# A change to a kernel

A Trainium2 kernel in Tile. Each change is traced through the code before it is run; then its result is given, and at the end why.

## The inputs

From the reference program:

~~~python
D_MODEL = 1024
BATCH = 1
SEQ = 1024
DEPTH = 1
CHUNK = 64
P_DIM = 256
SB_HEAD_DIM = 64
SB_WIDTH = 3 * D_MODEL // 8
SB_HEADS = SB_WIDTH // SB_HEAD_DIM
SB_QBLOCK = 128
ML_HEADS = 4
ML_WIDTH = 3 * D_MODEL // 8
ML_HEAD_DIM = ML_WIDTH // ML_HEADS
CONV_K = 4
SGU_WIDTH = D_MODEL - SB_WIDTH - ML_WIDTH
SGU_GROUPS = 4
SGU_GROUP_DIM = SGU_WIDTH // SGU_GROUPS
SGU_BLOCK = 128
IN_SPLITS = (SB_WIDTH, SB_WIDTH, SB_WIDTH, ML_WIDTH, ML_WIDTH, ML_WIDTH, ML_WIDTH, ML_HEADS, ML_HEADS, SGU_WIDTH, SGU_WIDTH)
N_IN = 3 * SB_WIDTH + 4 * ML_WIDTH + 2 * ML_HEADS + 2 * SGU_WIDTH
N_GROUPS = 4
EXPERTS_PER_GROUP = 8
N_EXPERTS = N_GROUPS * EXPERTS_PER_GROUP
TOP_K = 2
D_EXPERT = D_MODEL // 4
MOE_BLOCK = 512
EPS = 1e-6
kernel_name = "hymba_style_sb_mlstm_gmlp_hmoe_ple"
F32 = jnp.float32
~~~

The reference program's inputs, by name, type and shape:

~~~text
x: float32 [1, 1024, 1024]
p: float32 [1, 1, 1024, 256]
norm1_g: float32 [1, 1024]
w_in: float32 [1, 1024, 3208]
conv_w: float32 [1, 4, 768]
conv_b: float32 [1, 768]
igate_b: float32 [1, 4]
fgate_b: float32 [1, 4]
mnorm_g: float32 [1, 384]
sb_out_g: float32 [1, 384]
sgu_ln_g: float32 [1, 256]
sgu_ln_b: float32 [1, 256]
sgu_w: float32 [1, 4, 128, 128]
sgu_b: float32 [1, 4, 128]
sgu_out_g: float32 [1, 256]
w_out: float32 [1, 1024, 1024]
norm2_g: float32 [1, 1024]
router_gw: float32 [1, 1024, 4]
router_gb: float32 [1, 4]
router_ew: float32 [1, 1024, 32]
router_eb: float32 [1, 32]
w_gate: float32 [1, 32, 1024, 256]
w_up: float32 [1, 32, 1024, 256]
w_down: float32 [1, 32, 256, 1024]
ple_norm_g: float32 [1, 1024]
ple_gate_w: float32 [1, 1024, 1024]
ple_proj_w: float32 [1, 256, 1024]
final_g: float32 [1024]
~~~

## The kernel

This version passes the check below. Parts that the changes do not touch are left out, as marked.

~~~python
import math
from contextlib import ExitStack
import concourse.bass as bass
import concourse.tile as tile
from concourse import mybir
from concourse.bass import ds
from concourse.masks import make_identity
from concourse._compat import with_exitstack
F32 = mybir.dt.float32
F16 = mybir.dt.float16
I32 = mybir.dt.int32
AF = mybir.ActivationFunctionType
OP = mybir.AluOpType
AX = mybir.AxisListType
PSUM = bass.MemoryType.PSUM
DRAM = bass.MemoryType.DRAM
P = 128
S = 1024
D = 1024
NT = S // P
KT = D // P
EPS = 1e-6
SW = 64.0
ISW = 1.0 / SW
# ... lines 25 to 27 left out
HM = 4
DM = 96
WM = HM * DM
WU = 256
NG = 4
# ... lines 33 to 35 left out
NE = 32
EPG = 8
DE = 256
# ... lines 39 to 41 left out
NB = WM + 8
NWST = 6
FOUR = {mybir.EngineType.PE, mybir.EngineType.Activation, mybir.EngineType.DVE, mybir.EngineType.Pool}
@with_exitstack
def hybrid_kernel(ctx, tc, x, p, norm1_g, w_in, conv_w, conv_b, igate_b, fgate_b, mnorm_g, sb_out_g,
                  sgu_ln_g, sgu_ln_b, sgu_w, sgu_b, sgu_out_g, w_out, norm2_g,
                  router_gw, router_gb, router_ew, router_eb, w_gate, w_up, w_down,
                  ple_norm_g, ple_gate_w, ple_proj_w, final_g, out, dbg=None, stop=99):
    nc = tc.nc
    dbg = dbg or {}
    def pool(c, name, bufs=1, side="left", space=None):
        kw = {"space": space} if space is not None else {"side": side, "reuse_waits": "tile"}
        return c.enter_context(tc.tile_pool(name=name, bufs=bufs, **kw))
    const = pool(ctx, "const")
    dram = pool(ctx, "dram", space=DRAM)
    ps = pool(ctx, "ps", 1, space=PSUM)
    small = pool(ctx, "small", 4)
    jk = const.tile([P, D], F16, name="jk")
    turn = {}
    def bank(which, name, dt=F32, n=512):
        i = turn.get(which, 0)
        turn[which] = i + 1
        b = which[i % len(which)]
        return ps.tile([P, n], dt, tag="b" + b, name=name)
    def tap(name, view, src):
        if name in dbg:
            nc.sync.dma_start(view(dbg[name]), src)
    def rows(src, n):
        return bass.AP(tensor=src.tensor, offset=src.offset, ap=[[0, P], [1, n]])
    def rsq(ms, n, cnt, name, tag):
        a = small.tile([P, n], F32, name=name + "a", tag=tag + "a")
        nc.vector.tensor_scalar(a, ms, 1.0 / cnt, EPS, op0=OP.mult, op1=OP.add)
# ... lines 74 to 76 left out
    def rnorm(src, n, name, tag):
        ms = small.tile([P, 1], F32, name=name, tag=tag + "m")
        nc.scalar.activation(jk[:, :n], src, AF.Square, accum_out=ms)
        return rsq(ms, 1, n, name, tag)
    def split(hi, lo, src, scale):
        nc.scalar.activation(hi, src, AF.Copy, scale=scale)
        nc.vector.scalar_tensor_tensor(lo, src, scale, hi, op0=OP.mult, op1=OP.subtract)
    def mm3(o, a, w, first, last):
        nc.tensor.matmul(o, a[0], w[0], start=first, stop=False)
        nc.tensor.matmul(o, a[0], w[1], start=False, stop=False)
        nc.tensor.matmul(o, a[1], w[0], start=False, stop=last)
    nc.scalar.preload_act_table_set("natural_log_exp_and_others")
    nhalf = const.tile([P, 8], F32, name="nhalf")
    nc.vector.memset(nhalf, -0.5)
    ident = const.tile([P, P], F32, name="ident")
    make_identity(nc, ident)
    identh = const.tile([P, P], F16, name="identh")
    nc.vector.tensor_copy(identh, ident)
    negm = const.tile([P, P], F16, name="negm")
    nc.vector.memset(negm, 0.0)
    nc.gpsimd.affine_select(negm, negm, pattern=[[-1, P]], compare_op=OP.is_gt, fill=-60000.0,
                            base=0, channel_multiplier=1)
    wmask = const.tile([P, P], F32, name="wmask")
    nc.vector.memset(wmask, 0.0)
    nc.gpsimd.affine_select(wmask, wmask, pattern=[[1, P]], compare_op=OP.is_ge, fill=-1e30,
                            base=0, channel_multiplier=-1)
    tri = const.tile([P, P], F16, name="tri")
    nc.vector.memset(tri, 1.0)
    nc.gpsimd.affine_select(tri, tri, pattern=[[1, P]], compare_op=OP.is_gt, fill=0.0,
                            base=0, channel_multiplier=-1)
    ones = const.tile([P, P], F16, name="ones")
    nc.vector.memset(ones, 1.0)
    one1 = const.tile([P, 1], F32, name="one1")
    nc.vector.memset(one1, 1.0)
    gy = const.tile([P, D], F32, name="gy")
    COLS = const.tile([P, 4, NT, HM], F32, name="COLS")
    gates = const.tile([P, 2, NT, HM], F32, name="gates")
    vec = const.tile([P, 64], F32, name="vec")
    zqk = dram.tile([2 * WM, S], F32, name="zqk")
    zvb = dram.tile([S, HM * (DM + 1)], F32, name="zvb")
    zob = dram.tile([S, WM], F32, name="zob")
    zyc = dram.tile([S, WU], F32, name="zyc")
    mxd = dram.tile([NT * HM, P], F32, name="mxd")
# ... lines 120 to 126 stand in the diff
    hp = pool(cL, "hT")
    hTh = hp.tile([P, KT, S], F16, name="hTh")
    hTl = hp.tile([P, KT, S], F16, name="hTl")
    wp = pool(cL, "wp", 2)
    ev = pool(cL, "ev", 2)
    def load_w(name, cols):
        n = sum(c[1] for c in cols)
        wh = wp.tile([P, KT, NB], F16, name=name + "h", tag="wh")
        wl = wp.tile([P, KT, NB], F16, name=name + "l", tag="wl")
        parts = []
        for k0 in range(0, KT, 2):
            st = wp.tile([P, 2, NB], F32, name=f"{name}s{k0}", tag="wst", bufs=3)
            o = 0
            for c0, cn in cols:
                nc.sync.dma_start(st[:, :, o:o + cn],
                                  w_in[0, k0 * P:(k0 + 2) * P, c0:c0 + cn].rearrange("(k q) n -> q k n", q=P))
                o += cn
            parts.append((wh[:, k0:k0 + 2, :n], wl[:, k0:k0 + 2, :n], st[:, :, :n]))
        return wh, wl, parts
    def split_w(W):
        lo = lambda h, l, st: nc.vector.scalar_tensor_tensor(l, st, SW, h, op0=OP.mult, op1=OP.subtract)
        for n, (h, l, st) in enumerate(W[2]):
            if n:
                lo(*W[2][n - 1])
            nc.scalar.activation(h, st, AF.Copy, scale=SW)
            yield
        lo(*W[2][-1])
    def proj(name, m, n, ops, halves=True):
        pz = bank("012", name)
        for k in range(KT):
            a, w = ops(k)
            mm3(pz[:m, :n], a, w, k == 0, k == KT - 1)
            if halves and k == KT // 2 - 1:
                yield None
        yield pz
    def projT(name, W, c0, m, half):
        sl = slice(half * 512, half * 512 + 512)
        return proj(name, m, 512, lambda k: ([w[:, k, c0:c0 + m] for w in W[:2]], (hTh[:, k, sl], hTl[:, k, sl])))
    def projN(name, W, n, t, halves=True):
        sl = slice(t * P, t * P + P)
        return proj(name, P, n, lambda k: ((hTh[:, k, sl], hTl[:, k, sl]), [w[:, k, :n] for w in W[:2]]), halves)
    cR = ExitStack()
    yap = pool(cR, "yap", 1, "right")
    ya = yap.tile([P, NT, WA], F32, name="ya")
    cA = ExitStack()
    vp = pool(cA, "vp", 1, "right")
    V = vp.tile([P, NT, HA, 2, DA], F16, name="V")
    lgb = vp.tile([P, 2, WU], F32, name="lgb")
    swT = vp.tile([P, NG, P], F32, name="swT")
    uv = vp.tile([P, NT, 2, WU], F32, name="uv")
    qkp = pool(cA, "qkp", 2, "right")
    def qk_out(QK, qp, kp, half):
        QH, QL, KS = QK
        A, B = slice(0, 64), slice(64, 128)
        sl = slice(half * 512, half * 512 + 512)
        if qp is not None:
            for q, R in ((0, A), (1, B)):
                nc.scalar.activation(QH[R, q, sl], qp[R], AF.Copy, scale=ISW)
            for q, R in ((0, A), (1, B)):
                nc.vector.scalar_tensor_tensor(QL[R, q, sl], qp[R], ISW, QH[R, q, sl], op0=OP.mult, op1=OP.subtract)
            yield
            for T in (QH, QL):
                nc.sync.dma_start(T[B, 0, sl], T[A, 0, sl])
                nc.sync.dma_start(T[A, 1, sl], T[B, 1, sl])
        else:
            for q, R in ((0, A), (1, B)):
                nc.scalar.activation(KS[R, q, sl], kp[R], AF.Copy, scale=ISW)
            for q, R, O in ((0, A, B), (1, B, A)):
                nc.vector.scalar_tensor_tensor(KS[O, q, sl], kp[R], ISW, KS[R, q, sl],
                                               op0=OP.mult, op1=OP.subtract)
    def proj_qk(j, W, QK, *halves):
        for half in halves:
            yield projT(f"pq{j}{half}", W, 0, P, half), lambda pz: qk_out(QK, pz, None, half)
            yield projT(f"pk{j}{half}", W, P, P, half), lambda pz: qk_out(QK, None, pz, half)
    def qk_tiles(j):
        return [qkp.tile([P, 2, S], F16, name=f"{n}{j}", tag=n) for n in ("QH", "QL", "KS")]
    QKS = [qk_tiles(0)]
    with ExitStack() as cx:
        xp = pool(cx, "xp", 3, "right")
        g1 = xp.tile([P, D], F32, name="g1", bufs=1)
        vrow = xp.tile([64, P], F32, name="vrow", bufs=1)
        nc.vector.memset(vrow, 0.0)
        for t in range(NT):
            sl = slice(t * P, t * P + P)
            xt = xp.tile([P, D], F32, name=f"x{t}", tag="x")
            nc.sync.dma_start(xt, x[0, sl, :])
            if t == 0:
                nc.scalar.dma_start(g1, rows(norm1_g, D))
# ... lines 215 to 221 left out
            r = rnorm(xt, D, f"r1_{t}", "n1")
            nc.vector.scalar_tensor_tensor(xt, xt, r, g1, op0=OP.mult, op1=OP.mult)
            for k0 in (0, 4):
                pt = bank("56", f"pt{t}{k0}")
                for k in range(4):
                    nc.tensor.transpose(pt[:, k * P:(k + 1) * P], xt[:, (k0 + k) * P:(k0 + k + 1) * P], ident)
                split(hTh[:, k0:k0 + 4, sl], hTl[:, k0:k0 + 4, sl], pt.rearrange("p (k t) -> p k t", t=P), 1.0)
            *_, pz = projN(f"pv{t}", WV, WA, t)
            src = pz[:, :WA].rearrange("p (h d) -> p h d", d=DA)
            split(V[:, t, :, 0, :], V[:, t, :, 1, :], src, ISW)
# ... lines 232 to 236 left out
        nc.scalar.dma_start(vrow[8:16], ple_norm_g[0].rearrange("(k c) -> k c", c=P))
# ... lines 238 to 240 left out
        for src, o, n in ((sb_out_g, 0, WA), (mnorm_g, WA, WM), (sgu_out_g, WA + WM, WU)):
            nc.gpsimd.dma_start(gy[:, o:o + n], rows(src, n))
        pv = bank("56", "pvec")
        nc.tensor.transpose(pv[:, :64], vrow, ident[:64, :64])
        nc.vector.tensor_copy(vec, pv[:, :64])
        nc.gpsimd.dma_start(lgb[:, 0], rows(sgu_ln_g, WU))
        nc.gpsimd.dma_start(lgb[:, 1], rows(sgu_ln_b, WU))
        sw = xp.tile([P, NG, P], F32, name="sw", bufs=1)
        nc.sync.dma_start(sw, sgu_w[0].rearrange("g t s -> t g s"))
        nc.vector.memset(sw[0:64, :, 64:128], 0.0)
        pt = bank("56", "psw")
        for g in range(NG):
            nc.tensor.transpose(pt[:, g * P:(g + 1) * P], sw[:, g, :], ident)
        nc.vector.tensor_copy(swT, pt.rearrange("p (g t) -> p g t", t=P))
    at = pool(cA, "at", 2, "right")
    u2 = pool(cA, "u2", 2, "right")
    side = []
    fresh = []
    def advance():
        for g in list(side):
            if next(g, side) is side:
                side.remove(g)
    def sgu(i):
        u, vt = uv[:, i, 0], uv[:, i, 1].rearrange("p (g d) -> p g d", g=NG)
        st = u2.tile([P, NG, 6], F32, name=f"st{i}", tag="st")
        mv = u2.tile([P, NG, 2], F32, name=f"mv{i}", tag="mv")
        for g in range(NG):
            nc.vector.bn_stats(st[:, g], vt[:, g])
            nc.vector.bn_aggr(mv[:, g], st[:, g])
# ... lines 270 to 276 left out
        nc.gpsimd.tensor_tensor(vf, vf, lgb[:, 1], op=OP.add)
        yield
        pm = bank("012", f"pm{i}")
# ... lines 280 to 283 left out
        for g in range(NG):
            gs = slice(g * 64, g * 64 + 64)
            nc.vector.scalar_tensor_tensor(yc[:, gs], pm[:, gs], vec[:, 46 + g:47 + g], u[:, gs],
                                           op0=OP.add, op1=OP.mult)
        yield
        r = rnorm(yc, WU, f"ru{i}", "su")
# ... lines 290 to 292 left out
        tap("y", lambda d: d[i * P:(i + 1) * P, WA + WM:], yc)
    def uv_out(pz, a, t):
        nc.scalar.activation(uv[:, t, a], pz[:, :WU], AF.Copy, scale=ISW)
        yield
        if a and t == NT - 1:
            nc.scalar.activation(uv, uv, AF.Gelu_apprx_tanh)
            nc.scalar.preload_act_table_set("natural_log_exp_and_others")
            side.append(sgu_all())
    def proj_uv(a, W):
        for t in range(NT):
            yield projN(f"puv{a}{t}", W, WU, t, False), lambda pz: uv_out(pz, a, t)
    def sgu_all():
        live = []
        for n in range(2 * NT + 8):
            if n % 2 == 0 and n < 2 * NT:
                live.append(sgu(n // 2))
            for g in list(live):
                if next(g, side) is side:
                    live.remove(g)
            yield
    def ob_out(pz, t):
        zr = ev.tile([P, HM * (DM + 1)], F32, name=f"zob{t}", tag="zr", bufs=3)[:, :WM]
        nc.vector.tensor_scalar(gates[:, :, t], pz[:, WM:WM + 8].rearrange("p (q h) -> p q h", q=2), ISW, None, op0=OP.mult)
        nc.vector.tensor_scalar(zr, pz[:, :WM], -ISW, ZCLAMP, op0=OP.mult, op1=OP.min)
# ... lines 317 to 319 left out
        nc.scalar.activation(zr, zr, AF.Exp, scale=-1.0)
# ... lines 321 to 359 left out
        nc.scalar.activation(sg, sg, AF.Exp, scale=-1.0)
# ... lines 361 to 378 left out
        pt = bank("012", "grt")
# ... lines 380 to 394 left out
        pt = bank("012", "gre")
# ... lines 396 to 398 left out
        be = mi[:, HM + R:2 * R + HM]
# ... lines 400 to 404 left out
        pt = bank("012", "grm")
# ... lines 406 to 416 left out
        nc.scalar.activation(e3, m0, AF.Exp, scale=-1.0, bias=gb[:, 2:3])
        yield
        pt = bank("012", "grc")
# ... lines 420 to 423 left out
    class Step:
        def __init__(self, h, i):
            self.h, self.i, self.n = h, i, (i + 1) * P
# ... lines 427 to 456 left out
        def turned(self):
            h, i = self.h, self.i
            self.t = []
            for s0 in range(0, i + 1, 4):
                m = min(4, i + 1 - s0)
                pt = bank("56", f"at{h}{i}{s0}")
                for b in range(m):
                    nc.tensor.transpose(pt[:, b * P:(b + 1) * P], self.zc[:, (s0 + b) * P:(s0 + b + 1) * P], ident)
                self.t.append((m, pt))
# ... lines 466 to 482 left out
        def finish(self):
            h, i = self.h, self.i
            nc.vector.tensor_reduce(ya[:, i, h * DA:(h + 1) * DA], self.pa.rearrange("p l d -> p d l"),
                                    axis=AX.X, op=OP.add)
            if h == HA - 1:
                side.append(self.norm())
        def norm(self):
            i = self.i
            r = rnorm(ya[:, i], WA, f"ra{i}", "na")
            yield
            nc.vector.scalar_tensor_tensor(ya[:, i], ya[:, i], r, gy[:, 0:WA], op0=OP.mult, op1=OP.mult)
            tap("y", lambda d: d[i * P:(i + 1) * P, 0:WA], ya[:, i])
    def projections():
# ... lines 496 to 507 left out
        def run(groups, first):
            for g, (mms, then) in enumerate(groups):
                for pz in mms:
                    if pz is not None:
                        fresh.append(then(pz))
                    yield
                if g == first:
                    sp.append(split_w(nxt))
                    side.append(sp[0])
            for g in sp:
                for _ in g:
                    pass
            sp.clear()
# ... lines 521 to 527 left out
    with tc.manual_schedule(engines=FOUR):
# ... lines 529 to 563 left out
    wst = pool(ctx, "wst", NWST)
# ... lines 565 to 578 left out
    class Rows:
        def __init__(self, c):
            self.c, self.sl = c, slice(c * P, c * P + P)
        def load_m(self):
            c, sl = self.c, self.sl
# ... lines 584 to 592 left out
        def load_o(self):
            t, sl = self.c, self.sl
            self.yc = o2.tile([P, WU], F32, name=f"ycl{t}", tag="ycl")
            nc.sync.dma_start(self.yc, zyc[sl, :])
            self.xt = o2.tile([P, D], F32, name=f"xr{t}", tag="xr")
            nc.sync.dma_start(self.xt, x[0, sl, :])
        def decay(self):
# ... lines 600 to 619 left out
        def reads(self):
# ... lines 621 to 625 left out
            if c:
# ... lines 627 to 630 left out
                nc.vector.tensor_tensor(nd, nd, v97(pn), op=OP.add)
# ... lines 632 to 640 left out
            tap("hb_raw", lambda d: d[self.sl, :].rearrange("q (h d) -> q h d", d=DM), self.hh)
            self.sq = m2.tile([P, HM, DM], F32, name=f"jkm{c}", tag="jkm")
            nc.gpsimd.tensor_tensor(self.sq, self.hh, self.hh, op=OP.mult)
        def state(self):
            c = self.c
            if c == NT - 1:
                return
            pc = bank("3", f"pcs{c}")
# ... lines 649 to 653 left out
            else:
                for h in range(HM):
                    nc.vector.scalar_tensor_tensor(Cst[:, h], Cst[:, h], DC[:, c, h:h + 1], pc[:DM, h * 97:(h + 1) * 97],
                                                   op0=OP.mult, op1=OP.add)
        def gated(self):
            c, hh = self.c, self.hh
            ms = small.tile([P, HM], F32, name=f"msm{c}", tag="ms4")
            nc.vector.tensor_reduce(ms, self.sq, axis=AX.X, op=OP.add)
# ... lines 662 to 666 left out
            tap("y", lambda d: d[self.sl, WA:WA + WM], hf)
        def turned(self):
            t = self.c
            self.yT = o2.tile([P, 2, KT, P], F16, name=f"yT{t}", tag="yT")
            pts = []
            for a, y in enumerate((ya[:, t], self.yb)):
                pt = bank("67", f"yt{t}{a}")
                for b in range(3):
                    nc.tensor.transpose(pt[:, b * P:(b + 1) * P], y[:, b * P:(b + 1) * P], ident)
                nc.tensor.transpose(pt[:, 3 * P:], self.yc[:, a * P:(a + 1) * P], ident)
                pts.append(pt.rearrange("p (k t) -> p k t", t=P))
            for a, pt in enumerate(pts):
                split(self.yT[:, 0, 4 * a:4 * a + 4], self.yT[:, 1, 4 * a:4 * a + 4], pt, 1.0)
        def out_mm(self, nh):
            ns = slice(nh * 512, nh * 512 + 512)
            self.po = bank("01", f"po{self.c}{nh}")
            for j, k in enumerate(KMAP):
                mm3(self.po, (self.yT[:, 0, j], self.yT[:, 1, j]), (woh[:, k, ns], wol[:, k, ns]), j == 0, j == KT - 1)
        def residual(self, nh):
            t = self.c
            if nh == 0:
                self.h2 = o2.tile([P, D], F32, name=f"h2{t}", tag="h2")
            ns = slice(nh * 512, nh * 512 + 512)
            nc.vector.scalar_tensor_tensor(self.h2[:, ns], self.po, ISW, self.xt[:, ns], op0=OP.mult, op1=OP.add)
            if nh:
                nc.sync.dma_start(h2s[self.sl, :], self.h2)
                tap("h2", lambda d: d[self.sl, :], self.h2)
                self.r = rnorm(self.h2, D, f"ro{t}", "no")
        def normed(self):
            t = self.c
            nc.vector.scalar_tensor_tensor(self.xt, self.h2, self.r, g2, op0=OP.mult, op1=OP.mult)
            self.hl = o2.tile([P, 2, D], F16, name=f"hl{t}", tag="hl")
            nc.scalar.activation(self.hl[:, 0], self.xt, AF.Copy)
            eng = nc.vector if t == NT - 1 else nc.gpsimd
            eng.tensor_tensor(self.hl[:, 1], self.xt, self.hl[:, 0], op=OP.subtract)
            nc.sync.dma_start(hn2s[self.sl, :], self.hl.rearrange("p a n -> p (a n)"))
        def hidden(self):
            t = self.c
            self.hT = o2.tile([P, 2, KT, P], F16, name=f"h2T{t}", tag="h2T")
            for a in range(2):
                pt = bank("67", f"h2t{t}{a}", F16, 1024)
                for k in range(KT):
                    nc.tensor.transpose(pt[:, k * P:(k + 1) * P], self.hl[:, a, k * P:(k + 1) * P], identh)
                (nc.vector.tensor_copy if a else nc.scalar.copy)(self.hT[:, a], pt.rearrange("p (k t) -> p k t", t=P))
        def logits(self):
            t = self.c
            pr = bank("2", f"pr{t}")[:, :72].rearrange("p (a n) -> p a n", a=2)
            for k in range(KT):
                nc.tensor.matmul(pr.rearrange("p a n -> p (a n)"), self.hT[:, 0, k], wr[:, k].rearrange("p a n -> p (a n)"),
                                 start=(k == 0), stop=False)
                nc.tensor.matmul(pr[:, 0, :], self.hT[:, 1, k], wr[:, k, 0], start=False, stop=(k == KT - 1))
            ls = small.tile([P, 36], F32, name=f"ls{t}", tag="ls")
            nc.vector.tensor_reduce(ls, pr.rearrange("p a n -> p n a"), axis=AX.X, op=OP.add)
            lt = small.tile([P, 36], F32, name=f"lt{t}", tag="lt")
            nc.vector.scalar_tensor_tensor(lt, ls, ISW, rb, op0=OP.mult, op1=OP.add)
            tap("lg", lambda d: d[self.sl, :], lt)
# ... lines 723 to 725 left out
            nc.vector.tensor_reduce(gm, gl, axis=AX.X, op=OP.max)
# ... lines 727 to 733 left out
            nc.vector.tensor_reduce(top, eq, axis=AX.X, op=OP.max)
            nc.vector.tensor_scalar(eq, eq, top, -1e30, op0=OP.is_lt, op1=OP.mult)
            em = sm(NE, "em")
            nc.vector.tensor_tensor(em.rearrange("p (g e) -> p g e", e=EPG), el.rearrange("p (g e) -> p g e", e=EPG),
                                    eq.unsqueeze(2).to_broadcast([P, 4, EPG]), op=OP.add)
# ... lines 739 to 747 left out
            self.M = [sm(NE, "M1"), sm(NE, "M2")]
            for k in range(2):
                nc.vector.tensor_scalar(self.M[k], ei, xf[:, k:k + 1], None, op0=OP.is_equal)
            self.Mh = sm(NE, "Mh", F16)
            nc.vector.tensor_tensor(self.Mh, self.M[0], self.M[1], op=OP.add)
            dn = sm(1, "den")
            nc.vector.scalar_tensor_tensor(dn, dx, 1.0, gs, op0=OP.add, op1=OP.mult)
            nc.vector.reciprocal(dn, dn)
            nc.vector.tensor_scalar(vf32[:, t, 0, 2:3], dn, ISW, None, op0=OP.mult)
            nc.vector.scalar_tensor_tensor(vf32[:, t, 1, 2:3], dx, ISW, dn, op0=OP.mult, op1=OP.mult)
        def slots(self):
            t, sm, M = self.c, self.sm, self.M
            pp_ = bank("2", f"ppos{t}")[:, :NE]
            nc.tensor.matmul(pp_, tri, self.Mh, start=True, stop=False)
            nc.tensor.matmul(pp_, ones, Macc, start=False, stop=True)
            nc.vector.tensor_tensor(Macc, Macc, self.Mh, op=OP.add)
            slot = sm(NE, "slot")
            nc.vector.scalar_tensor_tensor(slot, pp_, float(NE), ei, op0=OP.mult, op1=OP.add)
# ... lines 766 to 769 left out
            for k in range(2):
                nc.gpsimd.tensor_copy(si[:, k:k + 1], sf[:, k:k + 1])
                s_ = nc.gpsimd.indirect_dma_start(
                    out=tab, out_offset=bass.IndirectOffsetOnAxis(ap=si[:, k:k + 1], axis=0),
                    in_=vals[:, t, k, :], in_offset=None)
                for o in sc:
                    tc.declare_no_dep(s_.ins, o.ins, reason="distinct rows")
                sc.append(s_)
    KMAP = (0, 1, 2, 6, 3, 4, 5, 7)
    T = [Rows(c) for c in range(NT)]
    nc.sync.dma_start(DC, bass.AP(tensor=dcd.tensor, offset=dcd.offset, ap=[[0, DM], [1, HM * NT]]).rearrange("p (s h) -> p s h", h=HM))
    T[0].load_m()
    T[1].load_m()
    with tc.tile_pool(name="wos", bufs=2, side="right", reuse_waits="tile") as wos:
        for k0 in range(0, KT, 2):
            st = wos.tile([P, 2, D], F32, name=f"wos{k0}", tag="wos")
            nc.sync.dma_start(st, w_out[0, k0 * P:(k0 + 2) * P, :].rearrange("(k q) n -> q k n", q=P))
            split(woh[:, k0:k0 + 2], wol[:, k0:k0 + 2], st, SW)
        nc.gpsimd.dma_start(g2, rows(norm2_g, D))
        wrs = wos.tile([P, KT, 36], F32, name="wrs", bufs=1)
        nc.sync.dma_start(wrs[:, :, 0:4], router_gw[0].rearrange("(k q) n -> q k n", q=P))
        nc.sync.dma_start(wrs[:, :, 4:36], router_ew[0].rearrange("(k q) n -> q k n", q=P))
        split(wr[:, :, 0], wr[:, :, 1], wrs, SW)
        nc.gpsimd.dma_start(rb[:, 0:4], rows(router_gb, 4))
        nc.gpsimd.dma_start(rb[:, 4:36], rows(router_eb, 32))
        fill = wos.tile([P, NE * S // P // 4, 4], I32, name="fill", bufs=1)
        nc.gpsimd.memset(fill, 0)
        nc.gpsimd.memset(fill[:, :, 0:2], BIG)
        for a in range(4):
            nc.gpsimd.dma_start(tab.rearrange("(a q r) c -> a q r c", q=P, a=4)[a], fill)
    wi = op_.tile([P, 4], F32, name="wi")
    nc.gpsimd.iota(wi, pattern=[[-1, 4]], base=4, channel_multiplier=0, allow_small_or_imprecise_dtypes=True)
    ei = op_.tile([P, NE], F32, name="ei")
    nc.gpsimd.iota(ei, pattern=[[1, NE]], base=0, channel_multiplier=0, allow_small_or_imprecise_dtypes=True)
    vals = op_.tile([P, NT, 2, 4], I32, name="vals")
    for k in range(2):
        nc.gpsimd.iota(vals[:, :, k, 0], pattern=[[P, NT]], base=0, channel_multiplier=1)
        nc.gpsimd.iota(vals[:, :, k, 1], pattern=[[P, NT]], base=k * S, channel_multiplier=1)
    nc.gpsimd.memset(vals[:, :, :, 3:4], 0)
    vf32 = vals.bitcast(F32)
    Macc = op_.tile([P, NE], F16, name="Macc")
    nc.vector.memset(Macc, 0.0)
    sc = []
    o2 = pool(cM, "o2", 2, "right")
    T[0].load_o()
    T[1].load_o()
    def load_e(e, wg, wu, wd):
        g = []
        for a, w in enumerate((wg, wu)):
            st = wst.tile([P, KT, DE], F32, name=f"gst{e}{a}", tag="wst")
            nc.sync.dma_start(st, w.rearrange("(k q) n -> q k n", q=P))
            g.append(st)
        st = wst.tile([P, 2, D], F32, name=f"dst{e}", tag="wst")
        nc.sync.dma_start(st, wd.rearrange("(k q) n -> q k n", q=P))
        return g, st
    def at_(c, f, *a):
        if 0 <= c < NT:
            getattr(T[c], f)(*a)
    with tc.manual_schedule(engines=FOUR):
        at_(0, "decay")
        for s in range(NT + 5):
            at_(s, "scores")
            at_(s - 3, "residual", 1)
            at_(s - 4, "hidden")
            at_(s - 2, "out_mm", 0)
            at_(s - 3, "normed")
            at_(s - 5, "slots")
            at_(s, "reads")
            at_(s - 2, "residual", 0)
            at_(s - 2, "out_mm", 1)
            at_(s, "state")
            at_(s, "gated")
            at_(s - 4, "logits")
            at_(s + 1, "decay")
            at_(s - 1, "turned")
            at_(s + 2, "load_m")
            at_(s + 2, "load_o")
    cnt = const.tile([1, NE], F32, name="cnt")
    mxi = const.tile([1, 1], I32, name="mxi")
    cnti = const.tile([1, NE], I32, name="cnti")
    pcn = bank("2", "pcn")[:, :NE]
    nc.tensor.matmul(pcn, ones, Macc, start=True, stop=True)
    nc.vector.tensor_copy(cnt, pcn[0:1])
    mxc = const.tile([1, 1], F32, name="mxc")
    nc.vector.tensor_reduce(mxc, cnt, axis=AX.X, op=OP.max)
    nc.vector.tensor_copy(cnti, cnt)
    nc.vector.tensor_copy(mxi, mxc)
    tabs = const.tile([P, NE, 4], I32, name="tabs")
    nc.gpsimd.dma_start(tabs, tab[0:P * NE].rearrange("(q e) c -> q e c", e=NE))
    cM.close()
# ... lines 860 to 916 stand in the diff
        for t in range(NT):
# ... lines 918 to 960 stand in the diff
                    with tc.If(n_e > b * CAP):
                        tb = ovc.tile([P, 4], I32, name="tbo")
                        nc.gpsimd.dma_start(tb, tab.rearrange("(b q e) c -> b q e c", q=CAP, e=NE)[ds(b, 1), :, ds(e, 1), :]
                                            .rearrange("b q e c -> q (b e c)"))
# ... lines 965 to 1010 stand in the diff
        'ple_norm_g', 'ple_gate_w', 'ple_proj_w', 'final_g']
_OUTS = [((1, 1024, 1024), 'float32')]
def kernel(**inputs):
    import numpy as _np
    import concourse.bacc as _bacc
    import concourse.tile as _tile
    from concourse import mybir as _mybir
    from concourse.bass_utils import run_bass_kernel_spmd as _run
    nc = _bacc.Bacc("TRN2", target_bir_lowering=False, num_devices=1)
    arrays, args = {}, []
    for name in _INS:
        a = _np.ascontiguousarray(inputs[name])
        arrays[f"in_{name}_dram"] = a
        args.append(nc.dram_tensor(f"in_{name}_dram", a.shape, _mybir.dt.from_np(a.dtype), kind="ExternalInput").ap())
    for i, (shape, dtype) in enumerate(_OUTS):
        dt = _mybir.dt.from_np(_np.dtype(dtype))
        args.append(nc.dram_tensor(f"out_{i}_dram", shape, dt, kind="ExternalOutput").ap())
    with _tile.TileContext(nc) as tc:
        hybrid_kernel(tc, *args)
    r = _run(nc, [arrays], core_ids=[0])
    got = tuple(r.results[0][f"out_{i}_dram"] for i in range(len(_OUTS)))
    return got[0]
~~~

## The check

Each version is built for the chip and then run in the instruction-level simulator with its race detector on. The run must end, and the outputs must be finite and agree with the reference within bounds. A version can fail by a data race, a semaphore race, a deadlock, NaN or inf, wrong values, a read of memory that it has not written, or a refusal by the build. The simulator fills memory that was never written with NaN and refuses most reads of bytes that still belong to an earlier tile. Tile gives a tile its slot at its first write; tiles of one tag take their slots in the order in which the code first writes them, while other ready work may be reordered; a deadlock over slots is found when the kernel is built. The race detector takes semaphore waits and drains, with what follows from them, as order. Queue order serves between TensorE's matmuls and transposes, except in the row-tile case below; on another engine it does not order a compute instruction's write after an earlier compute instruction's read, whatever the distance. It also counts as data races, when nothing orders them, two engines on one PSUM bank and 32-partition quadrant, reads included; two matmuls from different row tiles of one tiling mode into one bank and quadrant; and two Pool instructions in which different Q7 cores both read or both write the same 16 partitions, the cores being counted from each operand's start partition. A wait on an engine's compute instruction covers its earlier compute instructions. Most reads of SBUF or PSUM bytes last written under another tensor's name are refused, padding included.

## Change 1, to the kernel above

~~~diff
--- before.py
+++ after.py
@@ -120,7 +120,6 @@
     dcd = dram.tile([NT * HM, 1], F32, name="dcd")
     hn2s = dram.tile([S, 2 * D], F16, name="hn2s")
     h2s = dram.tile([S, D], F32, name="h2s")
-    pps = dram.tile([S, D], F32, name="pps")
     tab = dram.tile([S * NE, 4], I32, name="tab")
     ys = dram.tile([2 * S, D], F32, name="ys")
     cL = ExitStack()
@@ -860,57 +859,88 @@
     cO.close()
     cR.close()
     ysc = []
-    def expert(e, wg, wu, wd, tb, xg, wst, wx):
-        tbf = tb.bitcast(F32)
-        gw = [wx.tile([P, KT, 2 * DE], F16, name=f"g{a}{e}", tag=f"g{a}") for a in "hl"]
-        dw = [wx.tile([P, 2, D], F16, name=f"d{a}{e}", tag=f"d{a}") for a in "hl"]
-        for a, w in enumerate((wg, wu)):
-            st = wst.tile([P, KT, DE], F32, name=f"gst{e}{a}", tag="wst")
-            nc.sync.dma_start(st, w.rearrange("(k q) n -> q k n", q=P))
-            split(gw[0][:, :, a * DE:(a + 1) * DE], gw[1][:, :, a * DE:(a + 1) * DE], st, SW)
-        st = wst.tile([P, 2, D], F32, name=f"dst{e}", tag="wst")
-        nc.sync.dma_start(st, wd.rearrange("(k q) n -> q k n", q=P))
-        split(dw[0], dw[1], st, SW)
-        nc.gpsimd.indirect_dma_start(
-            out=xg.rearrange("p a k n -> p (a k n)"), out_offset=None, in_=hn2s,
-            in_offset=bass.IndirectOffsetOnAxis(ap=tb[:, 0:1], axis=0),
-            bounds_check=S - 1, oob_is_err=False)
-        xT = wx.tile([P, 2, KT, P], F16, name=f"xT{e}", tag="xT")
-        for a in range(2):
-            pt = bank("01", f"xt{e}{a}", F16, 1024)
+    class Expert:
+        def __init__(self, e, w, tb, xg, g, wx, wd):
+            self.e, self.tb, self.xg, self.g, self.wx, self.wd = e, tb, xg, g, wx, wd
+            self.w = w
+        def load(self):
+            self.st = load_e(self.e, *self.w)
+        def split_g(self, a):
+            if a == 0:
+                self.gw = [self.g.tile([P, KT, 2 * DE], F16, name=f"g{p_}{self.e}", tag=f"g{p_}") for p_ in "hl"]
+            cs = slice(a * DE, (a + 1) * DE)
+            split(self.gw[0][:, :, cs], self.gw[1][:, :, cs], self.st[0][a], SW)
+        def split_d(self):
+            self.dw = [self.wd.tile([P, 2, D], F16, name=f"d{p_}{self.e}", tag=f"d{p_}") for p_ in "hl"]
+            split(self.dw[0], self.dw[1], self.st[1], SW)
+        def gather(self):
+            nc.gpsimd.indirect_dma_start(
+                out=self.xg.rearrange("p a k n -> p (a k n)"), out_offset=None, in_=hn2s,
+                in_offset=bass.IndirectOffsetOnAxis(ap=self.tb[:, 0:1], axis=0),
+                bounds_check=S - 1, oob_is_err=False)
+        def turned(self):
+            self.xT = self.wx.tile([P, 2, KT, P], F16, name=f"xT{self.e}", tag="xT")
+            for a in range(2):
+                pt = bank("01", f"xt{self.e}{a}", F16, 1024)
+                for k in range(KT):
+                    nc.tensor.transpose(pt[:, k * P:(k + 1) * P], self.xg[:, a, k], identh)
+                (nc.vector.tensor_copy if a else nc.scalar.copy)(self.xT[:, a], pt.rearrange("p (k t) -> p k t", t=P))
+        def up(self):
+            self.pg = bank("23", f"pg{self.e}")
             for k in range(KT):
-                nc.tensor.transpose(pt[:, k * P:(k + 1) * P], xg[:, a, k], identh)
-            (nc.vector.tensor_copy if a else nc.scalar.copy)(xT[:, a], pt.rearrange("p (k t) -> p k t", t=P))
-        pg = bank("23", f"pg{e}")
-        for k in range(KT):
-            mm3(pg, (xT[:, 0, k], xT[:, 1, k]), (gw[0][:, k], gw[1][:, k]), k == 0, k == KT - 1)
-        sg_ = wx.tile([P, DE], F32, name=f"sgl{e}", tag="sgl")
-        nc.scalar.activation(sg_, pg[:, :DE], AF.Silu, scale=ISW)
-        hm = wx.tile([P, DE], F32, name=f"hm{e}", tag="hm")
-        nc.vector.scalar_tensor_tensor(hm, pg[:, DE:], ISW, sg_, op0=OP.mult, op1=OP.mult)
-        ph = bank("4", f"ph{e}")
-        for k in range(2):
-            nc.tensor.transpose(ph[:, k * P:(k + 1) * P], hm[:, k * P:(k + 1) * P], ident)
-        hT = wx.tile([P, 2, 2, P], F16, name=f"hT{e}", tag="hT")
-        split(hT[:, 0], hT[:, 1], ph[:, :2 * P].rearrange("p (k t) -> p k t", t=P), 1.0)
-        yo = wx.tile([P, D], F32, name=f"yo{e}", tag="yo")
-        for nh in range(2):
-            ns = slice(nh * 512, nh * 512 + 512)
-            pd = bank("56", f"pd{e}{nh}")
+                mm3(self.pg, (self.xT[:, 0, k], self.xT[:, 1, k]), (self.gw[0][:, k], self.gw[1][:, k]), k == 0, k == KT - 1)
+        def act(self):
+            sg_ = self.wx.tile([P, DE], F32, name=f"sgl{self.e}", tag="sgl")
+            nc.scalar.activation(sg_, self.pg[:, :DE], AF.Silu, scale=ISW)
+            self.hm = self.wx.tile([P, DE], F32, name=f"hm{self.e}", tag="hm")
+            nc.vector.scalar_tensor_tensor(self.hm, self.pg[:, DE:], ISW, sg_, op0=OP.mult, op1=OP.mult)
+        def hidden(self):
+            ph = bank("4", f"ph{self.e}")
             for k in range(2):
-                mm3(pd, (hT[:, 0, k], hT[:, 1, k]), (dw[0][:, k, ns], dw[1][:, k, ns]), k == 0, k == 1)
-            nc.scalar.activation(yo[:, ns], pd, AF.Copy, scale=tbf[:, 2:3])
-        s_ = nc.gpsimd.indirect_dma_start(
-            out=ys, out_offset=bass.IndirectOffsetOnAxis(ap=tb[:, 1:2], axis=0),
-            in_=yo, in_offset=None, bounds_check=2 * S - 1, oob_is_err=False)
-        for o in ysc if e != "o" else ():
-            tc.declare_no_dep(s_.ins, o.ins, reason="distinct rows")
-        ysc.append(s_)
-    cP = ExitStack()
-    c4 = ExitStack()
-    with ExitStack() as cp:
-        pj = pool(cp, "pj", 2, "right")
-        pw = [pj.tile([P, 2, D], F16, name=f"pj{a}", bufs=1) for a in "hl"]
+                nc.tensor.transpose(ph[:, k * P:(k + 1) * P], self.hm[:, k * P:(k + 1) * P], ident)
+            self.hT = self.wx.tile([P, 2, 2, P], F16, name=f"hT{self.e}", tag="hT")
+            split(self.hT[:, 0], self.hT[:, 1], ph[:, :2 * P].rearrange("p (k t) -> p k t", t=P), 1.0)
+        def down(self):
+            self.pd = []
+            for nh in range(2):
+                ns = slice(nh * 512, nh * 512 + 512)
+                pd = bank("56", f"pd{self.e}{nh}")
+                for k in range(2):
+                    mm3(pd, (self.hT[:, 0, k], self.hT[:, 1, k]), (self.dw[0][:, k, ns], self.dw[1][:, k, ns]),
+                        k == 0, k == 1)
+                self.pd.append(pd)
+        def scaled(self):
+            self.yo = self.wx.tile([P, D], F32, name=f"yo{self.e}", tag="yo")
+            for nh, pd in enumerate(self.pd):
+                nc.scalar.activation(self.yo[:, nh * 512:nh * 512 + 512], pd, AF.Copy, scale=self.tb.bitcast(F32)[:, 2:3])
+        def scatter(self):
+            s_ = nc.gpsimd.indirect_dma_start(
+                out=ys, out_offset=bass.IndirectOffsetOnAxis(ap=self.tb[:, 1:2], axis=0),
+                in_=self.yo, in_offset=None, bounds_check=2 * S - 1, oob_is_err=False)
+            if self.e != "o":
+                for o in ysc:
+                    tc.declare_no_dep(s_.ins, o.ins, reason="distinct rows")
+                ysc.append(s_)
+        def run(self):
+            self.load()
+            self.split_g(0)
+            self.split_g(1)
+            self.split_d()
+            self.gather()
+            for f in (self.turned, self.up, self.act, self.hidden, self.down, self.scaled, self.scatter):
+                f()
+    gp = pool(ctx, "gp", 1, "right")
+    pps = gp.tile([P, NT, D], F32, name="pps")
+    gpool = pool(ctx, "gpool", 2, "right")
+    hp3 = pool(ctx, "hp3", 3, "right")
+    fg = hp3.tile([P, D], F32, name="fg", bufs=1)
+    g3 = hp3.tile([P, D], F32, name="g3", bufs=1)
+    E = [Expert(e, (w_gate[0, e], w_up[0, e], w_down[0, e]), tabs[:, e], None, gpool, None, None) for e in range(NE)]
+    E[0].load()
+    E[1].load()
+    with tc.tile_pool(name="pj", bufs=2, side="right", reuse_waits="tile") as pj:
+        pw = gpool.tile([P, 2, 2, D], F16, name="pj", tag="gh")
+        pw = (pw[:, 0], pw[:, 1])
         st = wst.tile([P, 2, D], F32, name="pjs", tag="wst")
         nc.sync.dma_start(st, ple_proj_w[0].rearrange("(k q) n -> q k n", q=P))
         split(pw[0], pw[1], st, SW)
@@ -918,43 +948,25 @@
             sl = slice(t * P, t * P + P)
             pt_ = pj.tile([P, 256], F32, name=f"pp{t}", tag="pp")
             nc.sync.dma_start(pt_, p[0, 0, sl, :])
-            ptr = bank("7", f"ptr{t}")
+            ptr = bank("4", f"ptr{t}")
             for k in range(2):
                 nc.tensor.transpose(ptr[:, k * P:(k + 1) * P], pt_[:, k * P:(k + 1) * P], ident)
             pT = pj.tile([P, 2, 2, P], F16, name=f"pT{t}", tag="pT")
             split(pT[:, 0], pT[:, 1], ptr[:, :2 * P].rearrange("p (k t) -> p k t", t=P), 1.0)
-            po_ = pj.tile([P, D], F32, name=f"ppo{t}", tag="ppo")
             for nh in range(2):
                 ns = slice(nh * 512, nh * 512 + 512)
-                pd = bank("7", f"ppd{t}{nh}")
+                pd = bank("56", f"ppd{t}{nh}")
                 for k in range(2):
                     mm3(pd, (pT[:, 0, k], pT[:, 1, k]), (pw[0][:, k, ns], pw[1][:, k, ns]), k == 0, k == 1)
-                nc.scalar.activation(po_[:, ns], pd, AF.Copy, scale=ISW)
-            nc.sync.dma_start(pps[sl, :], po_)
-    gp = pool(cP, "gp", 1, "right")
-    pgh = gp.tile([P, KT, D], F16, name="pgh")
-    pgl = gp.tile([P, KT, D], F16, name="pgl")
-    wx = pool(c4, "wx", 2)
-    xgp = pool(c4, "xgp")
-    NX = 3
-    xgs = []
-    for i in range(NX):
-        xg = xgp.tile([P, 2, KT, P], F16, name=f"xg{i}")
-        nc.gpsimd.memset(xg, 0.0)
-        xgs.append(xg)
-    for e in range(NE):
-        expert(e, w_gate[0, e], w_up[0, e], w_down[0, e], tabs[:, e], xgs[e % NX], wst, wx)
-    g3s = const.tile([P, KT], F32, name="g3s")
-    nc.vector.tensor_scalar(g3s, vec[:, 8:16], SW, None, op0=OP.mult)
-    for k0 in range(0, KT, 2):
-        st = wst.tile([P, 2, D], F32, name=f"pgs{k0}", tag="wst")
-        nc.sync.dma_start(st, ple_gate_w[0, k0 * P:(k0 + 2) * P, :].rearrange("(k q) n -> q k n", q=P))
-        for k in range(2):
-            split(pgh[:, k0 + k], pgl[:, k0 + k], st[:, k], g3s[:, k0 + k:k0 + k + 1])
-    c4.close()
+                nc.scalar.activation(pps[:, t, ns], pd, AF.Copy, scale=ISW)
+    E[0].split_g(0)
+    E[0].split_g(1)
+    def at_e(e, f, *a):
+        if 0 <= e < NE:
+            getattr(E[e], f)(*a)
     over = nc.values_load(mxi, min_val=0, max_val=S)
     with tc.If(over > CAP):
-        with tc.tile_pool(name="ovc", bufs=1) as ovc:
+        with tc.tile_pool(name="ovc", bufs=1, side="right") as ovc:
             with tc.For_i(0, NE) as e:
                 with tc.For_i(1, S // CAP) as b:
                     n_e = nc.values_load(cnti[:, ds(e, 1)], min_val=0, max_val=S)
@@ -965,46 +977,124 @@
                         xg = ovc.tile([P, 2, KT, P], F16, name="xgo")
                         nc.gpsimd.memset(xg, 0.0)
                         sq = lambda w: w[0, ds(e, 1)].rearrange("o k n -> (o k) n")
-                        expert("o", sq(w_gate), sq(w_up), sq(w_down), tb, xg, ovc, ovc)
-    fp = pool(cP, "fp", 1, "right")
-    g5 = pool(cP, "g5", 2, "left")
-    fg = fp.tile([P, D], F32, name="fg")
+                        Expert("o", (sq(w_gate), sq(w_up), sq(w_down)), tb, xg, ovc, ovc, ovc).run()
+    c4 = ExitStack()
+    xgp = pool(c4, "xgp", 1, "right")
+    wx = pool(c4, "wx", 2, "right")
+    NX = 3
+    xgs = [xgp.tile([P, 2, KT, P], F16, name=f"xg{i}") for i in range(NX)]
+    for xg in xgs:
+        nc.gpsimd.memset(xg, 0.0)
+    for e in range(NE):
+        E[e].xg, E[e].wx, E[e].wd = xgs[e % NX], wx, wx
+    E[0].split_d()
+    E[1].split_g(0)
+    h3s = []
+    def load_h3(t):
+        h3 = hp3.tile([P, D], F32, name=f"h3{t}", tag="h3")
+        nc.sync.dma_start(h3, h2s[t * P:(t + 1) * P, :])
+        h3s.append(h3)
     nc.gpsimd.dma_start(fg, rows(final_g, D))
-    for t in range(NT):
-        sl = slice(t * P, t * P + P)
-        h3 = g5.tile([P, D], F32, name=f"h3{t}", tag="h3", bufs=3)
-        nc.sync.dma_start(h3, h2s[sl, :])
-        y0 = g5.tile([P, 2, D], F32, name=f"y0{t}", tag="y0")
-        nc.sync.dma_start(y0, ys.rearrange("(k s) n -> s k n", k=2)[sl])
-        pq = g5.tile([P, D], F32, name=f"pq{t}", tag="pq")
-        nc.sync.dma_start(pq, pps[sl, :])
-        nc.vector.tensor_tensor(h3, h3, y0[:, 0], op=OP.add)
-        nc.vector.tensor_tensor(h3, h3, y0[:, 1], op=OP.add)
-        tap("h3", lambda d: d[sl, :], h3)
-        hn = g5.tile([P, D], F32, name=f"hn{t}", tag="hn")
-        r = rnorm(h3, D, f"rg{t}", "n3")
-        nc.vector.tensor_scalar(hn, h3, r, None, op0=OP.mult)
-        hT3 = g5.tile([P, 2, KT, P], F16, name=f"h3T{t}", tag="h3T")
-        for k0 in range(0, KT, 4):
-            pt = bank("01", f"h3t{t}{k0}")
-            for k in range(4):
-                nc.tensor.transpose(pt[:, k * P:(k + 1) * P], hn[:, (k0 + k) * P:(k0 + k + 1) * P], ident)
-            split(hT3[:, 0, k0:k0 + 4], hT3[:, 1, k0:k0 + 4], pt.rearrange("p (k t) -> p k t", t=P), 1.0)
-        gt = g5.tile([P, D], F32, name=f"gt{t}", tag="gt")
-        for nh in range(2):
+    nc.gpsimd.dma_start(g3, rows(ple_norm_g, D))
+    E[0].gather()
+    E[1].gather()
+    with tc.manual_schedule(engines=FOUR):
+        E[0].turned()
+        for e in range(NE + 2):
+            at_e(e + 2, "load")
+            at_e(e - 2, "scatter")
+            at_e(e + 2, "gather")
+            at_e(e, "up")
+            if e:
+                at_e(e + 1, "split_g", 0)
+            if e:
+                at_e(e, "split_d")
+            at_e(e, "act")
+            at_e(e + 1, "turned")
+            at_e(e, "hidden")
+            at_e(e + 1, "split_g", 1)
+            at_e(e - 1, "down")
+            at_e(e - 1, "scaled")
+            if e == NE - 2:
+                pst = []
+                for n in range(4):
+                    st = wst.tile([P, KT, DE], F32, name=f"pgs{n}", tag="wst")
+                    nc.sync.dma_start(st, ple_gate_w[0][:, n * DE:(n + 1) * DE].rearrange("(k q) n -> q k n", q=P))
+                    pst.append(st)
+                for t in range(3):
+                    load_h3(t)
+        at_e(NE - 1, "scatter")
+        pg_ = []
+        for n in range(4):
+            if n % 2 == 0:
+                pg_.append([gpool.tile([P, KT, 2 * DE], F16, name=f"pg{a}{n}", tag=f"g{a}") for a in "hl"])
+            cs = slice((n % 2) * DE, (n % 2 + 1) * DE)
+            split(pg_[-1][0][:, :, cs], pg_[-1][1][:, :, cs], pst[n], SW)
+    c4.close()
+    g5 = pool(ctx, "g5", 2, "right")
+    class Gate:
+        def __init__(self, t):
+            self.t, self.sl = t, slice(t * P, t * P + P)
+        def load(self):
+            t = self.t
+            if t >= 3:
+                load_h3(t)
+            self.h3 = h3s[t]
+            self.y0 = g5.tile([P, 2, D], F32, name=f"y0{t}", tag="y0", bufs=3)
+            nc.sync.dma_start(self.y0, ys.rearrange("(k s) n -> s k n", k=2)[self.sl])
+        def add(self):
+            for a in range(2):
+                nc.vector.tensor_tensor(self.h3, self.h3, self.y0[:, a], op=OP.add)
+            tap("h3", lambda d: d[self.sl, :], self.h3)
+            self.r = rnorm(self.h3, D, f"rg{self.t}", "n3")
+        def norm(self):
+            self.hn = g5.tile([P, D], F32, name=f"hn{self.t}", tag="hn")
+            nc.vector.scalar_tensor_tensor(self.hn, self.h3, self.r, g3, op0=OP.mult, op1=OP.mult)
+        def turned(self):
+            t = self.t
+            self.hT = g5.tile([P, 2, KT, P], F16, name=f"h3T{t}", tag="h3T")
+            for k0 in range(0, KT, 4):
+                pt = bank("01", f"h3t{t}{k0}")
+                for k in range(4):
+                    nc.tensor.transpose(pt[:, k * P:(k + 1) * P], self.hn[:, (k0 + k) * P:(k0 + k + 1) * P], ident)
+                split(self.hT[:, 0, k0:k0 + 4], self.hT[:, 1, k0:k0 + 4], pt.rearrange("p (k t) -> p k t", t=P), 1.0)
+        def mm(self, nh):
+            if nh == 0:
+                self.gt = g5.tile([P, D], F32, name=f"gt{self.t}", tag="gt")
+            self.pg = bank("2356", f"pgt{self.t}{nh}")
+            for k in range(KT):
+                mm3(self.pg, (self.hT[:, 0, k], self.hT[:, 1, k]), (pg_[nh][0][:, k], pg_[nh][1][:, k]), k == 0, k == KT - 1)
+        def gate(self, nh):
             ns = slice(nh * 512, nh * 512 + 512)
-            pg = bank("2356", f"pgt{t}{nh}")
-            for k in range(KT):
-                mm3(pg, (hT3[:, 0, k], hT3[:, 1, k]), (pgh[:, k, ns], pgl[:, k, ns]), k == 0, k == KT - 1)
-            nc.scalar.activation(gt[:, ns], pg, AF.Tanh, scale=0.5 * ISW)
-        nc.vector.tensor_scalar(gt, gt, 0.5, 0.5, op0=OP.mult, op1=OP.add)
-        nc.gpsimd.tensor_tensor(gt, gt, pq, op=OP.mult)
-        nc.vector.tensor_tensor(h3, h3, gt, op=OP.add)
-        r = rnorm(h3, D, f"rf{t}", "n4")
-        ot = g5.tile([P, D], F32, name=f"ot{t}", tag="ot")
-        nc.vector.scalar_tensor_tensor(ot, h3, r, fg, op0=OP.mult, op1=OP.mult)
-        nc.sync.dma_start(out[0, sl, :], ot)
-    cP.close()
+            nc.scalar.activation(self.gt[:, ns], self.pg, AF.Tanh, scale=0.5 * ISW)
+            nc.vector.scalar_tensor_tensor(self.gt[:, ns], self.gt[:, ns], 1.0, pps[:, self.t, ns], op0=OP.add, op1=OP.mult)
+            nc.vector.scalar_tensor_tensor(self.h3[:, ns], self.gt[:, ns], 0.5, self.h3[:, ns], op0=OP.mult, op1=OP.add)
+        def out(self):
+            r = rnorm(self.h3, D, f"rf{self.t}", "n4")
+            nc.vector.scalar_tensor_tensor(self.gt, self.h3, r, fg, op0=OP.mult, op1=OP.mult)
+            nc.sync.dma_start(out[0, self.sl, :], self.gt)
+    G = [Gate(t) for t in range(NT)]
+    def at_g(t, f, *a):
+        if 0 <= t < NT:
+            getattr(G[t], f)(*a)
+    G[0].load()
+    G[1].load()
+    with tc.manual_schedule(engines=FOUR):
+        at_g(0, "add")
+        at_g(0, "norm")
+        at_g(0, "turned")
+        at_g(1, "add")
+        at_g(1, "norm")
+        for t in range(NT + 1):
+            at_g(t + 2, "load")
+            at_g(t - 1, "gate", 1)
+            at_g(t, "mm", 0)
+            at_g(t - 1, "out")
+            at_g(t + 2, "add")
+            at_g(t + 1, "turned")
+            at_g(t, "gate", 0)
+            at_g(t, "mm", 1)
+            at_g(t + 2, "norm")
 _INS = ['x', 'p', 'norm1_g', 'w_in', 'conv_w', 'conv_b', 'igate_b', 'fgate_b', 'mnorm_g', 'sb_out_g',
         'sgu_ln_g', 'sgu_ln_b', 'sgu_w', 'sgu_b', 'sgu_out_g', 'w_out', 'norm2_g',
         'router_gw', 'router_gb', 'router_ew', 'router_eb', 'w_gate', 'w_up', 'w_down',
~~~

### Trace

1. The hunks, in diff order.
 - DRAM tile `pps` is removed.
 - `expert(...)` becomes class `Expert`, whose stages share `load_e`, pool `wst` (tag `wst`, `NWST = 6`), `gpool` tags `gh`/`gl`, and banks 01, 23, 4, 56.
 - New right-side pools: `gp` (`pps` in SBUF), `gpool` with 2 buffers, and `hp3`. `E[0].load()` and `E[1].load()` come ahead of the `pj` block. The `pj` weights move to tag `gh`.
 - In the `pj` loop, transposes go to bank 4 and products to banks 56; results go to SBUF `pps`.
 - `E[0].split_g` comes after the `pj` loop, and the overflow block uses `Expert("o", ...).run()`.
 - A manual schedule covers the experts, and the gate weights are split into `gh`/`gl` tiles.
 - The final phase becomes class `Gate`, with a second manual schedule.

2. Space on the right side.
 - `pps` takes 8*1024*4 = 32768 bytes per partition. `gpool` takes two tags * 2 * 8*512*2 = 32768. `hp3` takes 3*4096 + 4096 + 4096 = 20480.
 - In `c4`, `xgp` takes 3*4096 = 12288. `wx` takes 2*(4096+1024+1024+1024+4096+4096+4096) = 38912. The sum is 137216.
 - `wst` on the left takes 6*8192 = 49152, giving 186368, or 182 KiB. The printed constants add roughly 10 KiB. `small` has tags in left-out lines, so its total cannot be formed. Against about 208 KiB nothing here shows an overflow.
 - `g5` takes 24576 + 3*8192 = 49152, less than the `c4` pools it replaces.
 - The pools nest: `c4.close()` runs before `g5` opens, and `cM`, `cO` and `cR` are closed before `gp`.

3. Who holds the `wst` slots before `pjs`? `load_e` writes `gst{e}0`, `gst{e}1` and `dst{e}`, all `tag="wst"`, by `nc.sync.dma_start`. `E[0].load()` takes slots for gst00, gst01 and dst0. `E[1].load()` takes slots for gst10, gst11 and dst1. That makes six tiles in six slots. The next tile of the tag is `st = wst.tile([P, 2, D], F32, name="pjs", tag="wst")`, the seventh, first written by the DMA from `ple_proj_w`. It needs one of the six released.

4. Which of the six can be released early? A tile is released after all of its accessors.
 - gst00 is read by `E[0].split_g(0)` and gst01 by `E[0].split_g(1)`. Both calls stand after the `pj` loop.
 - dst0 is read by `E[0].split_d()`, and gst10 by `E[1].split_g(0)`. Both stand after the overflow block.
 - gst11 and dst1 are read inside the manual schedule.
 - No reader of the six precedes `pjs` in the code. This alone need not be fatal, because ready work outside a manual schedule may be reordered, so `E[0].split_g(0)` might be hoisted.

5. Can `E[0].split_g(0)` be hoisted ahead of the `pjs` DMA?
 - It first writes `self.gw[0]`, tag `gh` in `gpool`.
 - The first tile of tag `gh` is `pw = gpool.tile([P, 2, 2, D], F16, name="pj", tag="gh")`, first written by `split(pw[0], pw[1], st, SW)`.
 - Tiles of one tag are first written in code order, so gh0 may not be written before `pw`. The second `gh` buffer being free does not help, since the order binds and not the count.
 - `pw`'s first write reads `pjs`. The cycle is: `pjs` DMA -> release of a `wst` slot -> `E[0].split_g(0)` -> first write of gh0 -> first write of `pw` -> `pjs` DMA.

6. Is there a second way out through another slot?
 - gst01 goes through `gw[0]` of the same tile gh0, so it is held the same way.
 - gst10 and gst11 need gh1, which is later still in tag `gh`.
 - dst0 needs `split_d` on `wx` tag `dh`, where dh0 is the first of its tag and does not depend on `gh`. Its code position is after the `tc.If(over > CAP)` block. That block's body, `Expert("o", ...).run()`, calls `load_e`, which needs three more `wst` tiles later in the tag than `pjs`.
 - An `If` is scheduled as one unit, and the `wst` tiles inside it must be first written after `pjs`. Whether the scheduler could carry `E[0].split_d()` over that control flow is not shown. A move across is not to be expected.
 - dst1 is first read in the manual schedule at e = 1, behind `up(0)`, which needs gh0.
 
 The cycle stays closed.

7. Expert loop, slots.
 - At e = 0, `load(2)` needs three free slots, and of the earlier `wst` tiles all but gst11 and dst1 are split before the loop.
 - At e = 1, `load(3)` needs two free slots and one of dst1, gst20, gst21 and dst2 released; `split_g(2, 0)` and dst1's `split_d` stand a few lines later. The load is on the sync queue, which is not in `FOUR`, and `split_d(1)` waits for nothing behind it on that queue, so this closes.
 - `split_g(e+1, ·)` reuses the slot of gh(e-1), last read by `up(e-1)`, earlier in order.
 - dh(e) reuses dh(e-2), last read by `down(e-2)` at iteration e-1. This closes.
 - At e = 30, four `pgs` tiles are loaded. They need the slots of experts 30 and 31, whose splits occur at e = 30 and e = 31 and need no `pgs`.

8. Expert loop, banks and last trips.
 - `xt` on 01, `pg` on 23, `ph` on 4 and `pd` on 56 are separate tags whose earlier readers come earlier in order.
 - For e in 0..33, `at_e(e - 2, "scatter")` runs scatter for experts 0..31, expert 31 at e = 33. The line after the loop, `at_e(NE - 1, "scatter")`, scatters expert 31 again.
 - `ysc` already holds the first copy, and `tc.declare_no_dep(s_.ins, o.ins, reason="distinct rows")` removes the edge between them, although they write the same rows of `ys`. The Trainium skill's DMA page says two DMAs through one engine or queue are not ordered in their writes. The values are equal, but this is an unordered pair of writes. It is a real second fault if the kernel gets that far.

9. `Gate` phase.
 - `ys` is read by `G[0].load()` after the scatters, with Tile's edges.
 - g3 now scales `hn` in place of `g3s`, and the weights carry only `SW`. The result is mathematically the same.
 - `(tanh+1)*pps*0.5 + h3` equals the old formula.
 - `pgs` n = 0, 1 give columns 0..511 and n = 2, 3 give 512..1023, matching `pg_[nh]`.
 - y0 has three buffers, and `load(t+2)` reuses y0 of t-1, already added.
 - `self.pg` of `mm(1)` is read by `gate(t, 1)` in the next iteration before `mm(t+1, 0)` overwrites the attribute. This closes.

10. Weighing. The slot cycle of steps 3 to 6 is met while the kernel is scheduled and rests on two printed facts: six held `wst` tiles, and `pw` ahead of gh0 in tag `gh`. The doubled scatter in step 8 can only show in simulation, so it ranks second. The forecast is a deadlock over slots, reported by the build.

Verdict before the run: it deadlocks (chance of passing: 6 in 100).

### Result

The version deadlocked.

~~~text
DeadlockException: Deadlock detected!
Tile pjs_6700 (needed by I-6701, InstDMACopy from kernel.py::945) is waiting for a slot of tag 'wst' of pool 'wst' (bufs=6); all of that tag's slots are held by dst0_6688, dst1_6694, gst00_6684, gst01_6686, gst10_6690, gst11_6692.
Tile h33_10265 (needed by I-10266, InstDMACopy from kernel.py::995) is waiting for a slot of tag 'h3' of pool 'hp3' (bufs=3); all of that tag's slots are held by h30_10034, h31_10036, h32_10038.
Tile pT2_6757 (needed by I-6758, InstActivation from kernel.py::82) is waiting for a slot of tag 'pT' of pool 'pj' (bufs=2); all of that tag's slots are held by pT0_6709, pT1_6733.
Tile pp5_6824 (needed by I-6825, InstDMACopy from kernel.py::950) is waiting for a slot of tag 'pp' of pool 'pj' (bufs=2); all of that tag's slots are held by pp3_6776, pp4_6800.
Tile ptr3_6778 (needed by I-6779, InstMatmult from kernel.py::953) is waiting for a slot of tag 'b4' of pool 'ps' (bufs=1); all of that tag's slots are held by ptr2_6754.
If the tiles on a line above must be live at the same time, raise bufs= for their tag or give some of them another tag.
  line 1118, in kernel: with _tile.TileContext(nc) as tc:
~~~

## Trying a fix

Steps 3 to 6 found this: `pjs_6700` is the seventh tile of tag `wst` against `bufs=6`, and the first line names the six of `E[0].load()` and `E[1].load()` as holders. The `h33`, `pT2`, `pp5` and `ptr3` lines follow. Step 8's doubled scatter is mended too.

~~~diff
--- before.py
+++ after.py
@@ -938,5 +938,4 @@
     E = [Expert(e, (w_gate[0, e], w_up[0, e], w_down[0, e]), tabs[:, e], None, gpool, None, None) for e in range(NE)]
     E[0].load()
-    E[1].load()
     with tc.tile_pool(name="pj", bufs=2, side="right", reuse_waits="tile") as pj:
         pw = gpool.tile([P, 2, 2, D], F16, name="pj", tag="gh")
@@ -979,4 +978,5 @@
                         sq = lambda w: w[0, ds(e, 1)].rearrange("o k n -> (o k) n")
                         Expert("o", (sq(w_gate), sq(w_up), sq(w_down)), tb, xg, ovc, ovc, ovc).run()
+    E[1].load()
     c4 = ExitStack()
     xgp = pool(c4, "xgp", 1, "right")
@@ -1024,5 +1024,4 @@
                 for t in range(3):
                     load_h3(t)
-        at_e(NE - 1, "scatter")
         pg_ = []
         for n in range(4):
~~~

Before `pjs` only three `wst` slots are held, so it takes a fourth and `pw` can be written ahead of gh0. At the overflow block only dst0 is held, leaving five slots for three tiles. Expert 1 then finds five free, and the loop counts of step 7 stand. Expert 31 is scattered once, at e = 33. No pool grows. The remaining risk is a race or a wrong value in the two long schedules, which this deadlock hid. Chance of passing: 80 in 100.

The patched version passed the check.

The run confirms that the slot ring is gone and that the patched version passes, though it was not run on a chip. The patch cures the fault. It gives up expert 1's loads ahead of the `pj` and overflow blocks. By the code, writing `pjs` ahead of both expert loads is another place to mend. The removal of the second scatter was not tested alone.

## Why change 1 failed

The rule that decides the case comes from the check's description: tiles of one tag are first written in code order, so a free second `gh` buffer does not let gh0 pass `pw`. In the kernel before the change, `pjs` was loaded ahead of every expert load and the `pj` weights had their own pool, so no such ring existed.

On a chip. The build stops while the instructions are being ordered, so no program exists and nothing reaches a chip.

The trace in hindsight. Steps 3 to 5 decided it, and they hold.

Step 7 is false in "whose splits occur at e = 30 and e = 31". `at_e(e + 1, "split_g", ...)` splits both gst tiles of expert 30 at e = 29. dst30 and both gst tiles of expert 31 follow at e = 30, and only dst31 at e = 31. Its conclusion stands, since none of these splits needs a `pgs` tile.

Step 9 is false in "before `mm(t+1, 0)` overwrites the attribute": `self.pg` belongs to one `Gate` object, so `mm(t+1, 0)` sets it on `G[t + 1]`. What must come before `mm(t, 1)` is `gate(t, 0)`, and the loop has it so.

Step 6 rested partly on an expectation that `split_d` would not be moved over the `tc.If`; the result shows that no such escape was found. Step 8's doubled scatter of expert 31 is in the printed code, but no run reached it: the build stopped first, and the patched version lacks it.

To carry over. When loads are prefetched ahead of an existing user of the same tag, count the tiles held against `bufs`, and check whether at least one reader that would free a slot can run before the waiting load. It cannot if it must first write a tile of another tag queued behind that load's own consumer, or if it otherwise stands behind work that waits for the load.
